# A change to a kernel

A Trainium2 kernel in raw Bass. Each change is traced through the code before it is run; then its result is given, and at the end why.

## The inputs

From the reference program:

~~~python
D_MODEL = 1024
BATCH = 1
SEQ = 256
DEPTH = 1
NSA_HEADS = 8
NSA_KV_GROUPS = 2
NSA_HPG = NSA_HEADS // NSA_KV_GROUPS
NSA_HEAD_DIM = 64
CMP_LEN = 32
CMP_STRIDE = 16
CMP_HIDDEN = 256
SEL_BLOCK = 64
SEL_TOP_N = 16
N_LOCAL_SEL = 2
WINDOW = 512
Q_BLOCK = 128
RET_HEADS = 4
RET_QK_DIM = 128
RET_V_DIM = 256
RET_CHUNK = 128
ROPE_BASE = 10000.0
REL_BUCKETS = 32
REL_MAX_DIST = 128
N_GROUPS = 4
EXPERTS_PER_GROUP = 8
N_EXPERTS = N_GROUPS * EXPERTS_PER_GROUP
EXPERT_TOP_K = 2
EXPERT_FF = 256
EPS = 1e-6
NSA_Q_W = NSA_HEADS * NSA_HEAD_DIM
NSA_KV_W = NSA_KV_GROUPS * NSA_HEAD_DIM
RET_QK_W = RET_HEADS * RET_QK_DIM
RET_V_W = RET_HEADS * RET_V_DIM
SPLITS = (NSA_Q_W, 6 * NSA_KV_W, 3 * NSA_HEADS, RET_QK_W, RET_QK_W, RET_V_W, RET_V_W, D_MODEL, D_MODEL)
IN_PROJ_W = NSA_Q_W + 6 * NSA_KV_W + 3 * NSA_HEADS + 2 * RET_QK_W + 2 * RET_V_W + 2 * D_MODEL
kernel_name = 'hybrid_nsa_retention_hmoe_block'
_drawn_inputs = setup_inputs
def setup_inputs(seed: int = 0) -> dict:
    key = jax.random.key(seed)
    ks = jax.random.split(key, 24)
    f32 = jnp.float32
    def nrm(k, shape, scale):
        return jax.random.normal(k, shape, f32) * scale
    D = D_MODEL
    return {
        'x': nrm(ks[0], (BATCH, SEQ, D), 1.0),
        'rel_bias': nrm(ks[1], (REL_BUCKETS, NSA_HEADS), 0.5),
        'norm_mix': 1.0 + nrm(ks[2], (DEPTH, D), 0.01),
        'w_in': nrm(ks[3], (DEPTH, D, IN_PROJ_W), D ** -0.5),
        'cmp_pos_k': nrm(ks[4], (DEPTH, CMP_LEN, NSA_HEAD_DIM), 0.1),
        'cmp_k_w1': nrm(ks[5], (DEPTH, CMP_LEN * NSA_HEAD_DIM, CMP_HIDDEN), (CMP_LEN * NSA_HEAD_DIM) ** -0.5),
        'cmp_k_w2': nrm(ks[6], (DEPTH, CMP_HIDDEN, NSA_HEAD_DIM), CMP_HIDDEN ** -0.5),
        'cmp_pos_v': nrm(ks[7], (DEPTH, CMP_LEN, NSA_HEAD_DIM), 0.1),
        'cmp_v_w1': nrm(ks[8], (DEPTH, CMP_LEN * NSA_HEAD_DIM, CMP_HIDDEN), (CMP_LEN * NSA_HEAD_DIM) ** -0.5),
        'cmp_v_w2': nrm(ks[9], (DEPTH, CMP_HIDDEN, NSA_HEAD_DIM), CMP_HIDDEN ** -0.5),
        'ret_norm': 1.0 + nrm(ks[10], (DEPTH, RET_V_W), 0.01),
        'w_nsa_up': nrm(ks[11], (DEPTH, NSA_Q_W, D), NSA_Q_W ** -0.5),
        'w_ret_up': nrm(ks[12], (DEPTH, RET_V_W, D), RET_V_W ** -0.5),
        'w_out': nrm(ks[13], (DEPTH, D, D), D ** -0.5),
        'norm_ffn': 1.0 + nrm(ks[14], (DEPTH, D), 0.01),
        'w_router_group': nrm(ks[15], (DEPTH, D, N_GROUPS), D ** -0.5),
        'b_router_group': nrm(ks[16], (DEPTH, N_GROUPS), 0.01),
        'w_router_expert': nrm(ks[17], (DEPTH, D, N_EXPERTS), D ** -0.5),
        'b_router_expert': nrm(ks[18], (DEPTH, N_EXPERTS), 0.01),
        'moe_w_gate': nrm(ks[19], (DEPTH, N_EXPERTS, D, EXPERT_FF), D ** -0.5),
        'moe_w_up': nrm(ks[20], (DEPTH, N_EXPERTS, D, EXPERT_FF), D ** -0.5),
        'moe_w_down': nrm(ks[21], (DEPTH, N_EXPERTS, EXPERT_FF, D), EXPERT_FF ** -0.5),
        'norm_final': 1.0 + nrm(ks[22], (D,), 0.01),
    }
def setup_inputs(seed=0):
    import zlib
    import numpy as np
    out = dict(_drawn_inputs(seed))
    spreads = {}
    factors = {'norm_mix': 3.205,
     'cmp_pos_k': 23.311,
     'ret_norm': 37.26,
     'b_router_group': 40.152,
     'b_router_expert': 32.336,
     'norm_final': 180.055,
     'cmp_pos_v': 63.527,
     'norm_ffn': 8.0}
    for name, (base, spread) in spreads.items():
        noise = np.random.default_rng([zlib.crc32(name.encode()), seed]).standard_normal(out[name].shape)
        drawn = base * np.exp(spread * noise) if base else spread * noise
        out[name] = jnp.asarray(drawn.astype(out[name].dtype))
    for name, factor in factors.items():
        out[name] = (out[name] * factor).astype(out[name].dtype)
    return out
~~~

## The kernel

This version passes the check below. Parts that the changes do not touch are left out, as marked.

~~~python
from contextlib import ExitStack
import numpy as np
import concourse.bass as bass
from concourse import mybir
F32 = mybir.dt.float32
U32 = mybir.dt.uint32
ALU = mybir.AluOpType
ACT = mybir.ActivationFunctionType
AX = mybir.AxisListType.X
P = 128
D, S = 1024, 256
KT = D // P
TT = S // P
# ... lines 14 to 19 left out
RH, RQ, RV = 4, 128, 256
NG, EPG, NE, FF = 4, 8, 32, 256
EPS = 1e-6
C = 32
BE = P // C
NB = NE // BE
ROUNDS = S // C
# ... lines 27 to 29 left out
COLS = dict(q=0, kv=512, ga=1280, qr=1304, kr=1816, vr=2328, gr=3352, gate_a=4376, gate_r=5400)
# ... lines 31 to 41 left out
def shape_tables():
# ... lines 43 to 50 left out
    half = RQ // 2
    inv = (np.float32(10000.0) ** (-np.arange(half, dtype=np.float32) / np.float32(half))).astype(np.float32)
# ... lines 53 to 65 left out
    fold = np.tile(np.eye(C, dtype=np.float32), (P // C, 1))
    packed = np.concatenate([ident, mc, hm, io, rot, dec, tri, fold, io + np.float32(MEMBER)], 1)
    return dict(buckets=buckets, packed=np.ascontiguousarray(packed))
# ... lines 69 to 72 left out
C_ROT = C_IO + NE
# ... lines 74 to 76 left out
C_IOM = C_FOLD + C
C_END = C_IOM + C
# ... lines 79 to 89 left out
END_JOBS = [("urX", 3), ("urV", 4), ("urZ", 5), ("urW", 7), ("mT00", 2), ("mT01", 1), ("out0", 6), ("mT11", 0), ("out1", 5),
            ("mT10", 2), ("x2T00", 1), ("out2", 4), ("x2T01", 3), ("route0T", 2), ("route0", 0), ("out3", 1), ("x2T10", 2), ("out4", 3),
            ("pos0", 1), ("x2T11", 0), ("route1", 0), ("x2T12", 2), ("pos1", 2), ("counts", 2)]
PIECES = dict(out0=(0, 0, 512), out1=(0, 512, 1024), out2=(1, 0, 512), out3=(1, 512, 768), out4=(1, 768, 1024))
TURNED = dict(x2T00=("out0", 0, 4), x2T01=("out1", 4, 8), x2T10=("out2", 0, 4), x2T11=("out3", 4, 6), x2T12=("out4", 6, 8))
NTH = dict(vr=1, gr=2, ga=3, gb=4, un=5, ur=6)
BATCH_C = ["GU.c", "HT.c", "WT.c"]
# ... lines 97 to 104 stand in the diff
NBANK = 8
PLACE = {}
LAST_N = [0] * NBANK
_i = 0
for _job in JOBS:
    if isinstance(_job, tuple):
        _job, _b = _job
# ... lines 112 to 122 left out
DENSE = {b: (sum(list(BLOCK_COLS.values())[:i]), n) for i, (b, n) in enumerate(BLOCK_COLS.items())}
LAST_USE = dict(kv0="vs", kv1="vwg", q="qT1", qr="qr1", kr="kr1", w1k="hpk", w1v="hpv", vr0="vrW", vr1="vrW",
                gr0="grW", gr1="grW", ga0="gaW", ga1="gaW", gb0="gbW", gb1="gbW")
def build(nc, a, out):
    with ExitStack() as ctx:
        def sb(name, shape, dt=F32):
            return ctx.enter_context(nc.sbuf_tensor(name, shape, dt))
        def sem(name):
            return ctx.enter_context(nc.semaphore(name))
        bank = [ctx.enter_context(nc.psum_tensor(f"bank{i}", [P, 512], F32)) for i in range(NBANK)]
        full = [sem(f"full{i}") for i in range(NBANK)]
        emptied = [sem(f"emptied{i}") for i in range(NBANK)]
        def ps(job):
            return bank[PLACE[job][0]]
# ... lines 137 to 161 left out
        def early_small(rows, *shape):
# ... lines 163 to 166 left out
            return v.rearrange(f"p ({' '.join(names)}) -> p {' '.join(names)}", **dict(zip(names, shape)))
# ... lines 168 to 179 left out
        def small(*shape):
# ... lines 181 to 184 left out
            return v.rearrange(f"p ({' '.join(names)}) -> p {' '.join(names)}", **dict(zip(names, shape)))
# ... lines 186 to 210 left out
        late = sb("late", [P, 16])
# ... lines 212 to 223 left out
        nffn = cst[:, C_ROT:C_ROT + D]
# ... lines 225 to 230 left out
        fold = cst[:, C_FOLD:C_FOLD + C]
        iota = cst[:, C_IO:C_IO + NE]
        iota_member = cst[:, C_IOM:C_IOM + C]
# ... lines 234 to 254 left out
        o_sb = nsa[:, 1024:2048].rearrange("p (h n) -> p h n", h=2)
        m1 = cst[:, C_ROT + D:C_ROT + D + 512]
        hide = st[:, :].rearrange("p (f s) -> p f s", f=2)
        h2T = nsa[:, 0:1024].rearrange("p (k t) -> p k t", k=KT)
        xe = Tb[:, :].rearrange("p (t d) -> p t d", t=TT)
        final = pair_a[:, 0:2048].rearrange("p (t d) -> p t d", t=TT)
        squared = pair_a[:, 2048:4096].rearrange("p (t d) -> p t d", t=TT)
        xw = first_steps[:, :, 0:S]
        first_queries = first_steps[:, :, S:S + 512]
        x_squared = cst[:, C_ROT + D:C_ROT + D + 512]
# ... lines 265 to 275 left out
        s_brow, s_out, s_rep = sem("bias_rows_stored"), sem("out_stored"), sem("bias_table_repeated")
# ... lines 277 to 279 left out
        s_rs, s_rstd = sem("variance_ready"), sem("rstd_ready")
# ... lines 281 to 302 left out
        s_hch = sem("expert_vector_chain")
        s_P1, s_P6, s_P7 = sem("first_product"), sem("sixth_product"), sem("seventh_product")
        s_P1_kept, s_P6_read, s_P7_read = sem("first_product_kept"), sem("sixth_product_read"), sem("seventh_product_read")
        s_T1, s_T2, s_T3, s_T4 = (sem(f"weight_sum{i}") for i in range(1, 5))
        s_swished = sem("gate_quarter_swished")
        s_S, s_aS, s_rS = sem("h_sums"), sem("attention_sums"), sem("retention_sums")
        s_ga, s_gb = sem("attention_gate_tanh"), sem("retention_gate_tanh")
# ... lines 310 to 315 stand in the diff
                return pair_b[:, :]
            i = BLOCKS.index(block)
            return ring[:, (i % NSLOT) * SLOT:(i % NSLOT + 1) * SLOT]
        def loaded(block):
            if block == "out1":
                return s_out1, 16
            i = BLOCKS.index(block)
# ... lines 323 to 339 left out
        def weights_of(group):
            return dict(un=("upn",), ur=("upr0", "upr1")).get(group, (group + "0", group + "1"))
        def results(group):
# ... lines 343 to 345 left out
            return v[:, 0, 0:512], v[:, 0, 512:D], v[:, 1, 0:512], v[:, 1, 512:D]
# ... lines 347 to 352 left out
        GU = [b.rearrange("p (k j n) -> p k j n", k=2, j=BE)
              for b in (pair_a[:, :], slots[0], slots[1], slots[3], slots[2], pair_b[:, :], spare[:, :])]
        down_pairs = (pair_c[:, :], pair_d[:, :], nsa[:, 2048:6144], pair_e[:, :], pair_f[:, :])
        nf = cst[:, C_ROT:C_ROT + D]
        first_down = (nsa[:, 1024:2048], nf)
        extra_down = cst[:, C_ROT + D:C_ROT + 2 * D]
# ... lines 359 to 361 left out
        def down_home(i):
            return down_pairs[i // 2][:, i % 2 * 2 * D:(i % 2 + 1) * 2 * D]
        def down_half(i, h):
            return down_home(i)[:, h * D:(h + 1) * D]
# ... lines 366 to 381 left out
        def place(seg, job, r, b=0):
            i = SEG[seg].index(job)
            k = (i + SEG_BANK0[seg]) % 4
            base = LAST_N[k] + i // 4
            if seg != "first":
                base += SEG_N["first"][k]
            if seg == "last":
                base += (NB - 1) * SEG_N["body"][k]
            return k, r * ROUND_N[k] + b * SEG_N["body"][k] + base
        def step_full(*at):
            k, n = place(*at)
            return full[k], n + 1
        def step_out(*at):
            k, n = place(*at)
            return emptied[k], n + 1
        def piece_used(r, b, i):
            if i < PIECES_GU - 1:
                return s_used, (r * NB + b) * (PIECES_GU - 1) + i + 1
            return step_full("body", "GU.c", r, b)
# ... lines 401 to 404 left out
        def rounds(eng, body, name):
            left, ahead = body(0)
            more, over = f"{name}_more_rounds", f"{name}_rounds_over"
            eng.br_cond(left < 2, on_true=over, on_false=more).branch_hint(ahead)
            with nc.body(more, valid_engines=[eng.engine]):
                with eng.Fori(1, ROUNDS) as r:
                    with eng.If(r < left):
                        body(r)
# ... lines 413 to 415 left out
        def _(sp):
# ... lines 417 to 421 left out
            for i, ks in enumerate(FIRST):
# ... lines 423 to 425 left out
                w = slice(KT + ks[0] * (S + 512) if i else 0, KT + (ks[-1] + 1) * (S + 512))
# ... lines 427 to 440 left out
            def down_row(e, h=None):
# ... lines 442 to 445 left out
                at = e % 2 * 2 * D + (h or 0) * D
                return down_v[e // 2:e // 2 + 1].rearrange("e p n -> (e p) n")[:, at:at + (2 * D if h is None else D)]
            def first_gu(e):
                load_gu(e % NGU, e % BE, e - e % BE)
            def gu_half(e, k):
                w = slice(k * 2 * D, (k + 1) * 2 * D)
# ... lines 452 to 460 left out
            def round_dw(j, b):
# ... lines 462 to 466 left out
                first = j // 2
                row = down_v[first:NE // 2 - BE // 2 + first + 1][bass.ds(b * (BE // 2), 1)].rearrange("e p n -> (e p) n")
                sp.dma_start(down_home(j + BE), row[:, j % 2 * 2 * D:(j % 2 + 1) * 2 * D]).then_inc(s_dw_round[j], 16)
# ... lines 470 to 485 left out
            def vec(dst, src, s):
                sp.dma_start(dst, src.rearrange("(a n) -> a n", a=1).broadcast_to((P, D))).then_inc(s, 16)
# ... lines 488 to 531 left out
            def reload_dw(b):
                sp.wait_ge(*step_full("body", "O1.c", 0, b - 2))
# ... lines 534 to 542 left out
            def first_round():
# ... lines 544 to 548 left out
                for b in range(3, NB):
                    for j in range(BE - 1 if b == NB - 1 else BE):
                        reload_gu(b * BE + j)
                    if b == NB - 1:
                        e = NE - 1
                        sp.wait_ge(*piece_used(0, (e - NGU) // BE, (e - NGU) % BE))
                        home, source = GU[e % NGU].rearrange("p k j n -> p (k j n)"), expert(gate_up_v, BE - 1, NE - BE)
                        sp.dma_start(home[:, 0:2 * D], source[:, 0:2 * D]).then_inc(s_first_step, 16)
                        sp.dma_start(home[:, 2 * D:4 * D], source[:, 2 * D:4 * D]).then_inc(s_gu[e % NGU], 16)
                    reload_dw(b)
            def one_round(r):
# ... lines 560 to 566 stand in the diff
                    round_dw(j, 0)
                with sp.Fori(0, NB - 1) as b:
                    for j in range(BE):
                        sp.wait_ge(*piece_used(r, b, j))
                        load_gu(j, j, b * BE + BE)
                    sp.wait_ge(*step_full("body", "O1.c", r, b))
# ... lines 573 to 584 stand in the diff
            pool.memset(ones[:, :], 1.0).then_inc(s_ones, 1)
            pool.wait_ge(s_ms, 1)
            def rstd(n, col):
                pool.wait_ge(s_rs, n)
                pool.tensor_tensor(st[:, col + 32:col + 34], st[:, col:col + 2],
                                   late[:, 10:11].broadcast_to((P, 2)), ALU.pow).then_inc(s_rstd, 1)
            pool.memset(relb[:, :], 1.0).then_inc(s_relone, 1)
# ... lines 592 to 598 left out
            pool.tensor_tensor(route_fold, ident[:, ROUTE_ROWS[0]], ident[:, ROUTE_ROWS[1]], ALU.add).then_inc(s_fold, 1)
# ... lines 600 to 604 left out
            for i in range(2):
                for g in range(GROUPS):
                    win = X[:, i, g, :].rearrange("p (c u two) -> p u c two", u=8, two=2)
                    for hi in range(2):
                        ins = pool.tensor_tensor(Xb[:, i, 8 * hi:8 * hi + 8, g, 0:NCMP], win[:, :, hi:hi + NCMP, 0],
                                                 vecT[:, 24 + 16 * i + 8 * hi:32 + 16 * i + 8 * hi].unsqueeze(2).broadcast_to((P, 8, NCMP)), ALU.add)
# ... lines 611 to 619 left out
            link(pool.tensor_scalar(hid2[:, :], hid2[:, :], 0.044715, 1.0, ALU.mult, ALU.add))
            pool.tensor_tensor(hid2[:, :], hid2[:, :], hid[:, :], ALU.mult).then_inc(s_garg, 1)
            pool.wait_ge(s_th, 1)
            link(pool.tensor_scalar(hid2[:, :], hid2[:, :], 1.0, 1.0, ALU.mult, ALU.add))
            link(pool.tensor_tensor(hid2[:, :], hid2[:, :], hid[:, :], ALU.mult))
            for n in range(2):
                for g in range(GROUPS):
                    c0 = 64 + n * 32 + g * 16
                    ins = pool.tensor_copy(hidv[:, n, g * 64:(g + 1) * 64].rearrange("p (h c) -> p h c", h=4),
                                           hid2[:, c0:c0 + 16].unsqueeze(1).broadcast_to((P, 4, 16)))
# ... lines 630 to 632 left out
            def weighted(piece):
                t, c0, c1 = PIECES[piece]
                pool.wait_ge(*piece_ready(piece))
                pool.tensor_tensor(xe[:, t, c0:c1], x[:, t, c0:c1], nffn[:, c0:c1], ALU.mult).then_inc(s_xr, 1)
            def router_rstd(t):
                pool.wait_ge(s_rs, 6 + t)
                pool.tensor_tensor(st[:, 36 + t:37 + t], st[:, 4 + t:5 + t], late[:, 10:11], ALU.pow).then_inc(s_rstd, 1)
            pool.wait_ge(s_nffn, 16)
            weighted("out0")
            weighted("out1")
            router_rstd(0)
            weighted("out2")
            weighted("out3")
            weighted("out4")
            router_rstd(1)
            for t in range(TT):
                pool.wait_ge(s_rs, 8 + t)
                pool.tensor_tensor(late[:, 2 + t:3 + t], late[:, t:t + 1], late[:, 10:11], ALU.pow).then_inc(s_rstd, 1)
        @block.tensor
        def _(pe):
            def begin(job):
# ... lines 654 to 656 left out
                return bank[b]
# ... lines 658 to 662 left out
            def mm(o, l, r, s, e):
                return nc.tensor.matmul(o, l, r, start=s, stop=e)
            def features(job, block, c0s, n=512):
                o = begin(job)
                pe.wait_ge(*loaded(block))
                for i, c0 in enumerate(c0s):
                    for k in range(KT):
                        if job == "kvcT" and i == 0 and k % 2 == 0:
                            pe.wait_ge(s_h, k // 2 + 1)
                        ins = mm(o[:, i * S:(i + 1) * S], cols(block, n)[:, k, c0:c0 + P], hT[:, k, :], k == 0, k == KT - 1)
                done(job, ins)
            def tokens(job, block, ts, c0, w, n=512, h=hT):
                o = begin(job)
                pe.wait_ge(*loaded(block))
                for i, t in enumerate(ts):
                    for k in range(KT):
                        ins = mm(o[:, i * w:(i + 1) * w], h[:, k, t * P:(t + 1) * P], cols(block, n)[:, k, c0:c0 + w],
                                 k == 0, k == KT - 1)
                done(job, ins)
            def product(o, l, r, first=True, last=True, ks=None):
                n = l.shape[1]
                for k in ks or range(n):
                    ins = nc.tensor.matmul(o, l[:, k, :], r[:, k, :], start=first and k == 0, stop=last and k == n - 1, skip_group_check=True)
                return ins
            def transposes(job, srcs):
                o = begin(job)
                for i, s in enumerate(srcs):
                    ins = nc.tensor.transpose(o[:, i * P:(i + 1) * P], s, ident)
                done(job, ins)
            def scores(t, pr):
# ... lines 693 to 695 left out
                for b in range(2):
                    for i in range(2):
                        rows = slice(i * HD, (i + 1) * HD)
                        ins = mm(os[i][:, b * S:b * S + w], qT[rows, pr, t * P:(t + 1) * P],
# ... lines 700 to 1058 left out
            o2 = begin("out2")
# ... lines 1060 to 1067 left out
            o3 = begin("out3")
# ... lines 1069 to 1072 left out
            o4 = begin("out4")
# ... lines 1074 to 1084 left out
            def add(q, l, r, s, e, w=512):
                return nc.tensor.matmul(bank[4 + q][:, 0:w], l, r, start=s, stop=e, skip_group_check=True)
            def steps(seg, r, b, weights):
                def start(job):
                    k, n = place(seg, job, r, b)
                    pe.wait_ge(emptied[k], n)
                    return bank[k]
                def end(job, ins):
                    ins.then_inc(full[place(seg, job, r, b)[0]], 1)
                def out(job):
                    pe.wait_ge(*step_out(seg, job, r, b))
# ... lines 1096 to 1101 left out
                def gather_part(n, t, h, o):
                    ins = gather_steps(t, o, 4 * h, 4 * h + 4)
                    if t == 1:
                        ins.then_inc(full[place("body", f"G{h}.n", 0)[0]], 1)
                def gather(n):
                    g0 = start("G0.n")
# ... lines 1108 to 1111 left out
                    f0 = start("F0.n")
                    gather_steps(0, f0, 0, 2)
                    if isinstance(r, int):
                        g1 = start("G1.n")
# ... lines 1116 to 1120 left out
                    end("F0.n", gather_steps(1, f0, 0, 2))
                    end("G0.n", gather_steps(1, g0, 2, 4))
                    if not isinstance(r, int):
                        out("F0.n")
                        gather_rest(n)
                def gather_rest(n):
                    o = bank[place("first", "G1.n", r)[0]]
                    if not isinstance(r, int):
                        start("G1.n")
# ... lines 1130 to 1136 left out
                def weight_transposes(n):
# ... lines 1138 to 1141 left out
                    end(f"WT.c", ins)
                def gate_up():
                    o = start("GU.c")
                    for i in range(PIECES_GU):
                        w, _, wait, _ = weights[i]
                        halved = seg == "last" and isinstance(r, int) and i == PIECES_GU - 1
                        if not halved:
                            pe.wait_ge(*wait)
                        first = seg == "body" and isinstance(b, int) and b == 0
                        if first and i == 0:
                            pe.wait_ge(*step_out("first", "F0.n", r))
                        elif first and i == 1:
                            pe.wait_ge(*step_out("first", "G0.n", r))
                        elif i % 2 == 0:
                            if first:
                                gather_rest(n)
                                counts()
                            pe.wait_ge(*step_out("body", f"G{i // 2}.n", r, (NB - 1 if seg == "last" else b) - 1))
                        for k in range(2):
                            if halved:
                                pe.wait_ge(*(wait if k else (s_first_step, 16)))
                            for j in range(BE):
                                ins = mm(o[j * C:(j + 1) * C, :], hg[:, 2 * i + k, j * C:(j + 1) * C], w[:, k, j, :],
                                         i == 0 and k == 0, i == PIECES_GU - 1 and k == 1)
                            if first and i == 0 and k == 0:
# ... lines 1167 to 1169 left out
                    end("GU.c", ins)
                def turn_hidden():
# ... lines 1172 to 1175 left out
                    end("HT.c", ins)
                def down(h):
                    o = start(f"O{h}.c")
                    for j in range(BE):
                        pe.wait_ge(*weights[j][3][h])
                    for f in range(2):
                        for j in range(BE):
                            ins = mm(o[j * C:(j + 1) * C, :], hide[:, f, j * C:(j + 1) * C],
                                     weights[j][1][h][:, f, :], f == 0, f == 1)
                    end(f"O{h}.c", ins)
                def combine(h):
                    out(f"O{h}.c")
                    for t in range(TT):
                        ins = add(2 * t + h, selWT[:, t * P:(t + 1) * P], o_sb[:, h, :], False, False)
                n = r * NB + (NB - 1 if seg == "last" else b)
                if seg == "first":
                    gather(n)
                    return
                if seg == "last":
                    pe.wait_ge(s_nf, 16)
                    for h in range(2):
                        o = start(f"NF{h}.c")
                        end(f"NF{h}.c", mm(o[:, :], ones[0:1, :], nf[0:1, h * 512:(h + 1) * 512], True, True))
                gate_up()
                if seg == "body":
                    gather_half(n + 1, 0)
                turn_hidden()
                if seg == "body":
                    gather_half(n + 1, 1)
                weight_transposes(n)
                out("HT.c")
                if seg == "body":
                    down(0)
                    down(1)
                    out("WT.c")
# ... lines 1211 to 1232 stand in the diff
                    down_piece(q, 1, o)
# ... lines 1234 to 1248 stand in the diff
                    for j in range(BE):
                        if isinstance(r, int):
                            e = b * BE + j
                            i = e % NGU
                            gu = e // NGU + 1 + extra_loads(i, e >= NGU)
                            downs, waits = zip(*[down_of(e, h) for h in range(2)])
                        else:
# ... lines 1256 to 1260 left out
                steps("first", r, 0, None)
                if isinstance(r, int):
                    for b in range(NB - 1):
                        steps("body", r, b, weights(b))
                    left = rounds_left(pe)
                    steps("last", r, 0, weights(NB - 1))
                    return left
                with pe.Fori(0, NB - 1) as b:
                    steps("body", r, b, weights(b))
                steps("last", r, 0, weights(NB - 1))
            rounds(pe, one_round, "tensor")
        @block.scalar
        def _(act):
# ... lines 1274 to 1278 left out
            def copy(job, dst, src, scale=1.0):
                freed(job, nc.scalar.activation(dst, src, ACT.Copy, scale=scale))
# ... lines 1281 to 1302 left out
            nc.scalar.activation(sg[:, :, :], vwin[:, :, P:P + 24], ACT.Tanh, scale=0.5).then_inc(s_sg, 1)
            act.wait_ge(s_ms, 2)
            for i, nm in enumerate(("cmp_k_w2", "cmp_v_w2")):
# ... lines 1306 to 1313 left out
            def exps(h):
                act.wait_ge(s_neg, h + 1)
                for t in range(TT):
                    for b in range(2):
                        p = prob[:, h % 4, b, t * P:(2 * t + 1) * P] if t == 0 else prob[:, h % 4, b, P:384]
                        ins = nc.scalar.activation(p, p, ACT.Exp, bias=mneg[:, t, h, b:b + 1],
                                                   accum_out=sums[:, t, h, b:b + 1])
# ... lines 1321 to 1327 left out
            def swish(t, n):
# ... lines 1329 to 1334 left out
                nc.scalar.activation(dst, src, ACT.Tanh, scale=0.5).then_inc(s_gt, 1)
# ... lines 1336 to 1357 left out
            nc.scalar.activation(hid2[:, :], hid2[:, :], ACT.Tanh, scale=0.7978845608028654).then_inc(s_th, 1)
# ... lines 1359 to 1362 left out
            for g in range(GROUPS):
                for r in range(2):
                    nc.scalar.activation(Kc[r * HD:(r + 1) * HD, g, r, :], o[r * HD:(r + 1) * HD, g * 16:(g + 1) * 16],
                                         ACT.Copy, scale=0.5).then_inc(s_ac, 1)
# ... lines 1367 to 1391 left out
            def gate_tanh(group, q):
                dst = {"ga": gate_a, "gb": gate_b}[group][:, q // 2, q % 2 * 512:q % 2 * 512 + 512]
                s = {"ga": s_ga, "gb": s_gb}[group]
                if q == 0:
                    ins = nc.scalar.activation(dst, take(f"{group}X")[:, :], ACT.Tanh, scale=0.5)
# ... lines 1397 to 1401 left out
                nc.scalar.activation(dst, results(group)[q], ACT.Tanh, scale=0.5).then_inc(s, 1)
# ... lines 1403 to 1426 left out
            def squares(i, piece):
                t, c0, c1 = PIECES[piece]
                act.wait_ge(*piece_ready(piece))
                if i > 0:
                    act.wait_ge(s_sq, i)
                nc.scalar.activation(x_squared[:, 0:c1 - c0], x[:, t, c0:c1], ACT.Square, scale=D ** -0.5,
                                     accum_out=st[:, 204 + i:205 + i]).then_inc(s_sq, 1)
# ... lines 1434 to 1440 left out
            def normed(t):
                act.wait_ge(s_rstd, 6 + t)
                act.wait_ge(s_xr, (2, 5)[t])
                nc.scalar.activation(xe[:, t, :], xe[:, t, :], ACT.Copy, scale=st[:, 36 + t:37 + t]).then_inc(s_xn, 1)
            def seed(q):
                act.wait_ge(*is_emptied(("out2", "out1", "out0", "urW")[q]))
                for piece, (t, c0, c1) in PIECES.items():
                    if (t, c0 // 512) == divmod(q, 2):
                        act.wait_ge(*piece_ready(piece))
                nc.scalar.activation(bank[4 + q][:, :], x[:, q // 2, (q % 2) * 512:(q % 2 + 1) * 512], ACT.Copy).then_inc(s_seed, 1)
            def exps_router(t):
                act.wait_ge(s_rm, 2 * t + 1)
                nc.scalar.activation(rt[:, t, 108:109], rt[:, t, 48:49], ACT.Copy, scale=-1.0).then_inc(s_ra, 1)
                act.wait_ge(s_ra, 2 * t + 1)
                nc.scalar.activation(rt[:, t, 110:114], rt[:, t, 40:44], ACT.Exp, bias=rt[:, t, 108:109],
                                     accum_out=rt[:, t, 109:110]).then_inc(s_re, 1)
                act.wait_ge(s_rm, 2 * t + 2)
                nc.scalar.activation(rt[:, t, 115:116], rt[:, t, 96:97], ACT.Copy, scale=-1.0).then_inc(s_ra, 1)
                act.wait_ge(s_ra, 2 * t + 2)
                nc.scalar.activation(rt[:, t, 106:107], rt[:, t, 97:98], ACT.Exp, bias=rt[:, t, 115:116]).then_inc(s_re, 1)
            squares(0, "out0")
            turned("x2T00")
            squares(1, "out1")
# ... lines 1464 to 1469 left out
            squares(2, "out2")
# ... lines 1471 to 1473 left out
            squares(3, "out3")
            turned("x2T11")
            exps_router(0)
            squares(4, "out4")
# ... lines 1478 to 1481 left out
            def steps(seg, r, b):
                def out_of(job, dst, src=slice(0, 512)):
                    k, _ = place(seg, job, r, b)
                    act.wait_ge(*step_full(seg, job, r, b))
                    nc.scalar.activation(dst, bank[k][:, src], ACT.Copy).then_inc(emptied[k], 1)
                def gathered():
                    out_of("G0.n", hg[:, 0:4, :].rearrange("p k s -> p (k s)"))
                def tanh():
                    act.wait_ge(*step_full(seg, "GU.c", r, b))
                    nc.scalar.activation(hid_e, bank[place(seg, "GU.c", r, b)[0]][:, 0:FF], ACT.Tanh, scale=0.5).then_inc(s_tanh, 1)
                if seg == "first":
                    out_of("F0.n", hg[:, 0:2, :].rearrange("p k s -> p (k s)"), slice(0, 2 * P))
                    return
                if seg == "body" and isinstance(b, int) and b == NB - 2:
                    act.wait_ge(*step_full("body", "O0.c", 0, NB - 3))
                    act.dma_start(nf[0:1, :], a["norm_final"].rearrange("(a n) -> a n", a=1)).then_inc(s_nf, 16)
                if seg == "last":
                    for h in range(2):
                        out_of(f"NF{h}.c", nf[:, h * 512:(h + 1) * 512])
                tanh()
                if seg == "body":
                    gathered()
                out_of("HT.c", hide.rearrange("p f s -> p (f s)"), slice(0, 2 * P))
# ... lines 1505 to 1510 stand in the diff
                    for b in range(NB - 1):
                        steps("body", r, b)
                    left = rounds_left(act)
                    steps("last", r, 0)
                    return left
# ... lines 1516 to 1528 stand in the diff
                nc.scalar.activation(final[:, t, 0:512], final[:, t, 0:512], ACT.Copy, scale=late[:, 2 + t:3 + t]).then_inc(s_fq, 1)
            act.wait_ge(s_fq, TT)
            act.dma_start(out[0, P:2 * P, 0:512], final[:, 1, 0:512]).then_inc(s_out, 16)
        @block.vector
        def _(dve):
            chain = [0]
# ... lines 1535 to 1552 left out
            for t in range(TT):
                dve.wait_ge(s_x[t], 16)
                ins = V.tensor_tensor_reduce(gr[:, t, :], x[:, t, :], x[:, t, :], 1.0, 0.0, ALU.mult, ALU.add,
                                             st[:, 200 + t:201 + t])
            link(ins)
            tsc(st[:, 0:2], st[:, 200:202], 1.0 / D, EPS, ALU.mult, ALU.add).then_inc(s_rs, 1)
# ... lines 1559 to 1569 left out
            def rotate(nm, s, i, turns):
# ... lines 1571 to 1576 left out
                lo, hi = slice(0, 64), slice(64, P)
# ... lines 1578 to 1580 left out
                V.tensor_tensor(q, q, tmp, ALU.add).then_inc(s_rot, 1)
# ... lines 1582 to 1600 left out
            def left_sums(v, s, sums):
                a11, a12, a21, a22 = left(v)
                V.tensor_tensor(s[0], a21, a22, ALU.add).then_inc(sums, 1)
# ... lines 1604 to 1634 left out
            def fifth_product(group):
# ... lines 1636 to 1638 left out
                freed(f"{group}Z", V.tensor_tensor(c22, o[:, :], c21, ALU.add))
                o = take(f"{group}V")
                dve.wait_ge(*is_emptied(f"{group}Z"))
                freed(f"{group}V", V.tensor_tensor(c12, o[:, :], c22, ALU.add))
            def sixth_product(group):
# ... lines 1644 to 1646 left out
                V.tensor_tensor(c12, ps(f"{group}W")[:, :], c12, ALU.add).then_inc(s_P6_read, 1)
            def seventh_product(group):
                c22 = results(group)[3]
                dve.wait_ge(s_P7, NTH[group])
                V.tensor_tensor(c22, ps(f"{group}W")[:, :], c22, ALU.add).then_inc(s_P7_read, 1)
# ... lines 1652 to 1741 left out
            def swish(t, n):
# ... lines 1743 to 1748 left out
                else:
                    V.scalar_tensor_tensor(g, g, 1.0, y[:, t, n * 512:(n + 1) * 512], ALU.add, ALU.mult).then_inc(s_swished, 1)
# ... lines 1751 to 1772 left out
            def retained(t, hp):
# ... lines 1774 to 1781 left out
                tsc(st[:, 8 + 4 * i:10 + 4 * i], st[:, 120:124].rearrange("p (a b) -> p b a", b=2)[:, 1, :], EPS, None,
                    ALU.add, ALU.bypass).then_inc(s_rs, 1)
# ... lines 1784 to 1845 left out
            def merge(t, n):
                w = slice(n * 512, n * 512 + 512)
                V.tensor_tensor(gate_a[:, t, w], gate_a[:, t, w], gate_b[:, t, w], ALU.add).then_inc(s_mrg, 1)
# ... lines 1849 to 1883 left out
            def residual(piece):
                t, c0, c1 = PIECES[piece]
# ... lines 1886 to 1889 left out
            def partial_variance():
                dve.wait_ge(s_sq, 4)
                link(V.scalar_tensor_tensor(st[:, 200:201], st[:, 206:207], EPS, st[:, 207:208], ALU.add, ALU.add))
            def variance(t):
                dve.wait_ge(s_sq, (2, 5)[t])
                if t == 0:
                    ins = V.scalar_tensor_tensor(st[:, 4:5], st[:, 204:205], EPS, st[:, 205:206], ALU.add, ALU.add)
                else:
                    ins = V.tensor_tensor(st[:, 5:6], st[:, 200:201], st[:, 208:209], ALU.add)
                ins.then_inc(s_rs, 1)
            def places(t):
                o = take(f"pos{t}")
                V.tensor_tensor(selG[:, t, :, :], iota_member.unsqueeze(1).broadcast_to((P, BE, C)),
                                o[:, 0:BE].unsqueeze(2).broadcast_to((P, BE, C)), ALU.is_equal).then_inc(s_sel, 1)
                freed(f"pos{t}", tsc(posm[:, t, :], o[:, 0:NE], -MEMBER, None, ALU.add, ALU.bypass))
                dve.wait_ge(*is_emptied(f"pos{t}"))
            def batch_cols(v, t, c):
                return v[:, t, bass.ds(c * BE, BE)].unsqueeze(2).broadcast_to((P, BE, C))
            def chosen(m, t, c):
                V.tensor_tensor(selG[:, t, :, :], iota[:, 0:C].unsqueeze(1).broadcast_to((P, BE, C)),
                                batch_cols(posm, t, c), ALU.is_equal).then_inc(s_sel, 1)
            def router(t):
# ... lines 1912 to 1915 left out
                freed(f"route{t}", V.scalar_tensor_tensor(rt[:, t, 8:44], o[:, 0:NE + NG], st[:, 36 + t:37 + t], rbias[:, :], ALU.mult, ALU.add))
# ... lines 1917 to 1921 left out
                link(V.scalar_tensor_tensor(masked, rt[:, t, 60:64].unsqueeze(2).broadcast_to((P, NG, EPG)), NEG, le, ALU.mult, ALU.add))
# ... lines 1923 to 1928 left out
                V.tensor_tensor(comb1[:, t, :], onehot[:, t, 0, :], onehot[:, t, 1, :], ALU.add).then_inc(s_member, 1)
# ... lines 1930 to 1943 left out
            def count_rounds():
# ... lines 1945 to 1947 left out
                link(tsc(nround[:, 8:16], iota[:, 0:ROUNDS], -float(C), nround[:, 0:1], ALU.mult, ALU.add))
                link(tsc(nround[:, 8:16], nround[:, 8:16], 0.0, None, ALU.is_gt, ALU.bypass))
                link(V.tensor_reduce(nround[:, 1:2], nround[:, 8:16], AX, ALU.add))
                V.tensor_copy(nround_i[:, :], nround[:, 1:2]).then_inc(s_nr, 1)
            def routing_weights():
                dve.wait_ge(s_re, 4)
                link(tsc(rt[:, :, 107:108], rt[:, :, 106:107], 1.0, None, ALU.add, ALU.bypass))
# ... lines 1955 to 1961 left out
                for t in range(TT):
                    ins = V.scalar_tensor_tensor(comb[:, t, :], onehot[:, t, 1, :], rt[:, t, 121:122], comb[:, t, :], ALU.mult, ALU.add)
                link(ins)
            def steps(seg, r, b):
                n = r * NB + b
                def out_of(job, dst, src=slice(0, 512)):
                    k, _ = place(seg, job, r, b if seg == "body" else 0)
                    dve.wait_ge(*step_full(seg, job, r, b if seg == "body" else 0))
                    V.tensor_copy(dst, bank[k][:, src]).then_inc(emptied[k], 1)
                def gathered():
                    out_of("G1.n", hg[:, 4:8, :].rearrange("p k s -> p (k s)"))
                def hidden():
                    dve.wait_ge(s_tanh, n + 1)
                    k, _ = place(seg, "GU.c", r, b if seg == "body" else 0)
                    V.scalar_tensor_tensor(hid_e, hid_e, 1.0, bank[k][:, 0:FF], ALU.add, ALU.mult).then_inc(s_hch, 1)
                    dve.wait_ge(s_hch, n + 1)
                    V.tensor_tensor(hid_e, hid_e, bank[k][:, FF:2 * FF], ALU.mult).then_inc(emptied[k], 1)
# ... lines 1979 to 1986 left out
                if seg == "first":
                    if not isinstance(r, int):
                        V.tensor_scalar(posm[:, :, :], posm[:, :, :], -float(C), None, ALU.add, ALU.bypass).then_inc(s_shift, 1)
# ... lines 1990 to 1992 left out
                    out_of("G0.n", hg[:, 2:4, :].rearrange("p k s -> p (k s)"), slice(0, 2 * P))
# ... lines 1994 to 2000 left out
                if seg == "body":
                    dve.wait_ge(s_w, n + 1)
                    select(b + 1)
                hidden()
                if seg == "body":
                    gathered()
                    dve.wait_ge(*step_full(seg, "WT.c", r, b))
                    select_weights(n + 1, b + 1)
                    out_of("O1.c", o_sb[:, 1, :])
# ... lines 2010 to 2017 stand in the diff
                    for b in range(NB - 1):
                        steps("body", r, b)
                    left = rounds_left(dve)
                    steps("last", r, NB - 1)
                    return left
# ... lines 2023 to 2046 stand in the diff
def expert_rows(gate, up, down):
    def by_row(w):
        return w[0].reshape(NB, BE, KT // 2, 2, P, FF).transpose(0, 2, 4, 3, 1, 5)
    gate_up = np.stack([by_row(gate), by_row(up)], 5).reshape(NE, P, 2 * KT * FF)
    halves = down[0].reshape(NE, FF // P, P, 2, D // 2).transpose(0, 3, 2, 1, 4).reshape(NE, 2, P, D)
    last = down[0][NE - BE:].reshape(BE, FF // P, P, 2, 2, 256).transpose(4, 1, 3, 2, 0, 5)
    halves[NE - BE:] = last.reshape(BE, 2, P, D)
    pairs = halves.reshape(NE // 2, 2, 2, P, D).transpose(0, 3, 1, 2, 4).reshape(NE // 2, P, 4 * D)
    pairs[0] = np.concatenate([halves[0].reshape(-1), halves[1].transpose(1, 0, 2).reshape(-1)]).reshape(P, 4 * D)
    return dict(moe_gate_up=gate_up, moe_down=pairs)
def columns(x, w_qr, norm_mix, norm_ffn, ret_norm, pos_k, pos_v):
# ... lines 2058 to 2062 left out
    return dict(first_steps=steps, vec_cols=np.concatenate(rows, 0).T)
W_IN = dict(kv0=(512, 1024), kv1=(1024, 1304), q=(0, 512), qr=(1304, 1816), kr=(1816, 2328), vr0=(2328, 2840), vr1=(2840, 3352),
            gr0=(3352, 3864), gr1=(3864, 4376), ga0=(4376, 4888), ga1=(4888, 5400), gb0=(5400, 5912), gb1=(5912, 6424))
def dense_rows(w_in, w1k, w1v, nsa_up, ret_up, w_out):
    whole = dict(w1k=(w1k, 0, 16), w1v=(w1v, 0, 16), upn=(nsa_up, 0, 4), upr0=(ret_up, 0, 4), upr1=(ret_up, 4, 8))
    made = []
    for b in DENSE:
        if b in W_IN:
            w, k0, k1, c0, c1 = w_in, 0, KT, *W_IN[b]
        elif b in ("out0", "out1"):
            c0 = 512 * int(b[3])
            w, k0, k1, c1 = w_out, 0, KT, c0 + 512
        else:
            w, k0, k1 = whole[b]
            c0, c1 = 0, w.shape[2]
        if b == "out1":
            made.append(w[0][:, c0:c1].reshape(KT, P, 2, 256).transpose(1, 2, 0, 3).reshape(P, -1))
            continue
        made.append(w[0][k0 * P:k1 * P, c0:c1].reshape(k1 - k0, P, c1 - c0).transpose(1, 0, 2).reshape(P, -1))
    return dict(dense=np.concatenate(made, 1))
def kernel(**inputs):
# ... lines 2084 to 2089 left out
    w_qr = inputs["w_in"][0][:, slice(*W_IN["qr"])]
    tables.update(columns(inputs["x"], w_qr, *(inputs[n] for n in ("norm_mix", "norm_ffn", "ret_norm", "cmp_pos_k", "cmp_pos_v"))))
# ... lines 2092 to 2096 left out
    out = nc.dram_tensor("out_0", (1, S, D), F32, kind="ExternalOutput").ap()
# ... lines 2098 to 2100 left out
~~~

## The check

Each version is built for the chip and then run in the instruction-level simulator with its race detector on. The run must end, and the outputs must be finite and agree with the reference within bounds. A version can fail by a data race, a semaphore race, a deadlock, NaN or inf, wrong values, a read of memory that it has not written, or a refusal by the build. The simulator fills memory that was never written with NaN and refuses most reads of bytes that still belong to an earlier tile. The race detector takes semaphore waits and drains, with what follows from them, as order. Queue order serves between TensorE's matmuls and transposes, except in the row-tile case below; on another engine it does not order a compute instruction's write after an earlier compute instruction's read, whatever the distance. It also counts as data races, when nothing orders them, two engines on one PSUM bank and 32-partition quadrant, reads included; two matmuls from different row tiles of one tiling mode into one bank and quadrant; and two Pool instructions in which different Q7 cores both read or both write the same 16 partitions, the cores being counted from each operand's start partition. A wait on an engine's compute instruction covers its earlier compute instructions. Most reads of SBUF or PSUM bytes last written under another tensor's name are refused, padding included.

## Change 1, to the kernel above

~~~diff
--- before.py
+++ after.py
@@ -97,8 +97,9 @@
 PIECES_GU = KT // 2
 ROUTE_ROWS = (slice(0, NG + NE), slice(64, 64 + NG + NE))
 FINAL_C = ["NF0.c", "NF1.c"]
-SUMMED = ((0, 0), (1, 0), (0, 1), (1, 1))
-SEG = dict(first=["G0.n", "F0.n", "G1.n"], body=BATCH_C + ["G0.n", "O0.c", "G1.n", "O1.c"], last=FINAL_C + BATCH_C + [f"O{q}.c" for q in range(4)])
+SUMMED = [(t, half, columns, part) for half, columns, part in ((0, slice(0, 512), 4), (1, slice(0, 256), 6), (1, slice(256, 512), 11))
+          for t in range(2)]
+SEG = dict(first=["G0.n", "F0.n", "G1.n"], body=BATCH_C + ["G0.n", "O0.c", "G1.n", "O1.c"], last=FINAL_C + BATCH_C + [f"O{q}.c" for q in range(5)])
 SEG_BANK0 = dict(first=len(BATCH_C) % 4, body=0, last=0)
 SEG_N = {s: [sum((i + SEG_BANK0[s]) % 4 == b for i in range(len(js))) for b in range(4)] for s, js in SEG.items()}
 ROUND_N = [SEG_N["first"][b] + (NB - 1) * SEG_N["body"][b] + SEG_N["last"][b] for b in range(4)]
@@ -310,6 +311,7 @@
         s_member = sem("members_added")
         s_half_used = sem("first_step_of_first_piece_used")
         s_M, s_seed, s_sum, s_fsq = sem("membership_ready"), sem("sums_seeded"), sem("sums_complete"), sem("final_squares")
+        s_part, s_lastsq = sem("mean_squares_but_last_piece"), sem("last_squares")
         s_xnf, s_fin, s_fq = sem("final_weighted"), sem("right_half_ready"), sem("left_half_ready")
         def slot(block):
             if block == "out1":
@@ -560,7 +562,7 @@
                 if isinstance(r, int):
                     first_round()
                     return rounds_left(sp)
-                sp.wait_ge(*step_full("last", "O3.c", r - 1))
+                sp.wait_ge(*step_out("last", "O4.c", r - 1))
                 for j in range(BE):
                     load_gu(j, j, 0)
                 for j in range(BE):
@@ -573,12 +575,15 @@
                     for j in range(BE):
                         round_dw(j, b + 1)
             rounds(sp, one_round, "sync")
+            sp.wait_ge(s_fin, 1)
+            sp.dma_start(out[0, 0:P, 512:768], final[:, 0, 512:768]).then_inc(s_out, 16)
             sp.wait_ge(s_fq, 1)
             sp.dma_start(out[0, 0:P, 0:512], final[:, 0, 0:512]).then_inc(s_out, 16)
-            for t in range(TT):
-                sp.wait_ge(s_fin, t + 1)
-                sp.dma_start(out[0, t * P:(t + 1) * P, 512:D], final[:, t, 512:D]).then_inc(s_out, 16)
-            sp.wait_ge(s_out, 64)
+            sp.wait_ge(s_fin, 2)
+            sp.dma_start(out[0, 0:P, 768:D], final[:, 0, 768:D]).then_inc(s_out, 16)
+            sp.wait_ge(s_fin, 3)
+            sp.dma_start(out[0, P:2 * P, 512:D], final[:, 1, 512:D]).then_inc(s_out, 16)
+            sp.wait_ge(s_out, 80)
         @block.gpsimd
         def _(pool):
             pool.memset(late[:, 10:11], -0.5).then_inc(s_ms, 1)
@@ -1211,22 +1216,21 @@
                     combine(0)
                     combine(1)
                     return
-                def final_sums(q, ts=range(TT)):
-                    w = slice(q % 2 * 256, q % 2 * 256 + 256)
-                    out(f"O{q}.c")
-                    for t in ts:
+                def final_sums(q, c0=0, c1=256):
+                    w = slice(q % 2 * 256 + c0, q % 2 * 256 + c1)
+                    for t in range(TT):
                         ins = nc.tensor.matmul(bank[4 + 2 * t + q // 2][:, w], selWT[:, t * P:(t + 1) * P], o_sb[:, q // 2, w],
                                                start=False, stop=True, skip_group_check=True)
-                        if q % 2:
+                        if q and c1 == 256:
                             ins.then_inc(s_sum, 1)
-                def down_piece(q, f, o):
+                def down_piece(q, f, o, c0=0, c1=256):
                     homes, waits = weights[2 * (q % 2) + f][1], weights[2 * (q % 2) + f][3]
                     pe.wait_ge(*waits[q // 2])
                     w = homes[q // 2].rearrange("p k n -> p (k n)").rearrange("p (j n) -> p j n", j=BE)
                     for j in range(BE):
-                        ins = mm(o[j * C:(j + 1) * C, 0:256], hide[:, f, j * C:(j + 1) * C], w[:, j, :], f == 0, f == 1)
+                        ins = mm(o[j * C:(j + 1) * C, 0:c1 - c0], hide[:, f, j * C:(j + 1) * C], w[:, j, c0:c1], f == 0, f == 1)
                     if f == 1:
-                        end(f"O{q}.c", ins)
+                        end(f"O{q + c0 // 128}.c", ins)
                 def down_quarter(q):
                     o = start(f"O{q}.c")
                     down_piece(q, 0, o)
@@ -1234,15 +1238,25 @@
                 down_quarter(0)
                 down_quarter(1)
                 out("WT.c")
+                out("O0.c")
                 final_sums(0)
+                o2 = start("O2.c")
+                down_piece(2, 0, o2)
+                out("O1.c")
                 final_sums(1)
-                down_quarter(2)
-                o3 = start("O3.c")
-                down_piece(3, 0, o3)
-                final_sums(2, (0,))
-                down_piece(3, 1, o3)
-                final_sums(2, (1,))
-                final_sums(3)
+                down_piece(2, 1, o2)
+                out("O2.c")
+                final_sums(2)
+                o3, o4 = start("O3.c"), start("O4.c")
+                down_piece(3, 0, o3, 0, 128)
+                down_piece(3, 0, o4, 128, 256)
+                down_piece(3, 1, o3, 0, 128)
+                down_piece(3, 1, o4, 128, 256)
+                pe.wait_ge(s_fsq, r * 4 + 4)
+                out("O3.c")
+                final_sums(3, 0, 128)
+                out("O4.c")
+                final_sums(3, 128, 256)
             def one_round(r):
                 def weights(b):
                     ws = []
@@ -1505,6 +1519,14 @@
                 out_of("WT.c", selWT[:, :], slice(0, S))
                 if seg == "body":
                     out_of("O0.c", o_sb[:, 0, :])
+                else:
+                    for i in range(4):
+                        act.wait_ge(s_sum, r * 6 + i + 1)
+                        squares(i).then_inc(s_fsq, 1)
+            def squares(i):
+                t, h, w, part = SUMMED[i]
+                return nc.scalar.activation(squared[:, t, h * 512 + w.start:h * 512 + w.stop], bank[4 + 2 * t + h][:, w], ACT.Square,
+                                            scale=D ** -0.5, accum_out=late[:, part + t:part + t + 1])
             def one_round(r):
                 steps("first", r, 0)
                 if isinstance(r, int):
@@ -1516,13 +1538,12 @@
                 with act.Fori(0, NB - 1) as b:
                     steps("body", r, b)
                 steps("last", r, 0)
-                act.wait_ge(s_sum, r * 4 + 4)
+                act.wait_ge(s_sum, r * 6 + 6)
                 nc.scalar.activation(late[:, 9:10], ident[:, 0:1], ACT.Copy)
             rounds(act, one_round, "scalar")
-            for i, (t, h) in enumerate(SUMMED):
+            for i in (4, 5):
                 act.wait_ge(s_sum, i + 1)
-                nc.scalar.activation(squared[:, t, h * 512:(h + 1) * 512], bank[4 + 2 * t + h][:, :], ACT.Square, scale=D ** -0.5,
-                                     accum_out=late[:, 4 + 2 * t + h:5 + 2 * t + h]).then_inc(s_fsq, 1)
+                squares(i).then_inc(s_lastsq, 1)
             for t in range(TT):
                 act.wait_ge(s_xnf, t + 1)
                 act.wait_ge(s_rstd, 8 + t)
@@ -2010,8 +2031,13 @@
                 else:
                     for h in range(2):
                         dve.wait_ge(*step_out(seg, f"NF{h}.c", r, 0))
-                    for q in range(4):
+                    for q in range(3):
                         out_of(f"O{q}.c", o_sb[:, q // 2, q % 2 * 256:q % 2 * 256 + 256], slice(0, 256))
+                    for t in range(TT):
+                        dve.wait_ge(s_fsq, r * 4 + t + 1)
+                        V.tensor_tensor(final[:, t, 0:512], bank[4 + 2 * t][:, :], nf[:, 0:512], ALU.mult).then_inc(s_xnf, 1)
+                    out_of("O3.c", o_sb[:, 1, 256:384], slice(0, 128))
+                    out_of("O4.c", o_sb[:, 1, 384:512], slice(0, 128))
             def one_round(r):
                 steps("first", r, 0)
                 if isinstance(r, int):
@@ -2023,24 +2049,18 @@
                 with dve.Fori(0, NB - 1) as b:
                     steps("body", r, b)
                 steps("last", r, NB - 1)
-                dve.wait_ge(s_sum, r * 4 + 4)
+                dve.wait_ge(s_sum, r * 6 + 6)
                 V.memset(late[:, 8:9], 0.0)
             rounds(dve, one_round, "vector")
-            def weighted(t, h):
-                w = slice(h * 512, (h + 1) * 512)
-                return V.tensor_tensor(final[:, t, w], bank[4 + 2 * t + h][:, :], nf[:, w], ALU.mult)
-            def mean_square(t):
-                V.scalar_tensor_tensor(late[:, t:t + 1], late[:, 4 + 2 * t:5 + 2 * t], EPS, late[:, 5 + 2 * t:6 + 2 * t],
-                                       ALU.add, ALU.add).then_inc(s_rs, 1)
+            dve.wait_ge(s_fsq, 4)
+            V.scalar_tensor_tensor(late[:, 13:15], late[:, 4:6], EPS, late[:, 6:8], ALU.add, ALU.add).then_inc(s_part, 1)
+            dve.wait_ge(s_part, 1)
             for t in range(TT):
-                dve.wait_ge(s_fsq, t + 1)
-                weighted(t, 0).then_inc(s_xnf, 1)
-            for t in range(TT):
-                dve.wait_ge(s_fsq, 3 + t)
-                mean_square(t)
-            for t in range(TT):
+                dve.wait_ge(s_lastsq, t + 1)
+                V.tensor_tensor(late[:, t:t + 1], late[:, 13 + t:14 + t], late[:, 11 + t:12 + t], ALU.add).then_inc(s_rs, 1)
+            for t, c0, c1 in ((0, 512, 768), (0, 768, D), (1, 512, D)):
                 dve.wait_ge(s_rstd, 8 + t)
-                V.scalar_tensor_tensor(final[:, t, 512:D], bank[5 + 2 * t][:, :], late[:, 2 + t:3 + t], nf[:, 512:D],
+                V.scalar_tensor_tensor(final[:, t, c0:c1], bank[5 + 2 * t][:, c0 - 512:c1 - 512], late[:, 2 + t:3 + t], nf[:, c0:c1],
                                        ALU.mult, ALU.mult).then_inc(s_fin, 1)
 _INS = ["x", "rel_bias", "cmp_k_w2", "cmp_v_w2", "norm_ffn", "w_router_group", "b_router_group",
         "w_router_expert", "b_router_expert", "norm_final"]
~~~

### Trace

**Step 1. Hunks.**
- Tables: `SUMMED` becomes six (t, half, columns, part) entries. `SEG["last"]` grows to ten jobs, O0..O4.
- Semaphores: `s_part` and `s_lastsq` are added.
- SP: the round-start wait moves from full O3 to emptied O4. There are four output DMAs on SP and the total is 80.
- PE last segment: order of outs and sums, O3/O4 as 128-column halves, a wait on `s_fsq`.
- ACT: four squares per round inside the last segment and two after the rounds. A second `squares` is defined.
- DVE: O0..O2 out, two products into `final`, O3/O4 out; new mean-square arithmetic in `late` 4:8 and 11:15; three right-half pieces.

**Step 2. Job placement.** Last: NF0 bank 0, NF1 bank 1, GU 2, HT 3, WT 0, O0 1, O1 2, O2 3, O3 0, O4 1. The per-bank counts `SEG_N["last"]` are [3,3,2,2], and `i // 4` gives O3 and O4 ordinal 2. `ROUND_N` is derived from these counts, so later rounds start correctly. `end(f"O{q + c0 // 128}.c")` with q=3, c0=128 names O4, and with c0=0 it names O3.

**Step 3. Can two open groups harm each other?** O3 and O4 interleave f=0 and f=1, but in banks 0 and 1. The Trainium skill's PSUM page limits a start flag's clearing to one bank and the written quadrants. `start("O3.c")` waits for WT emptied, `start("O4.c")` for O0 emptied. Both were already waited for earlier by `out`.

**Step 4. Shapes.** O3: `w[:, j, 0:128]` into `o[..., 0:128]`; DVE copies 0:128 to `o_sb[:, 1, 256:384]`; `final_sums(3, 0, 128)` uses w=256:384. O4: 128:256 into 0:128, copied to 384:512, summed at 384:512. These agree, and the outputs start at partitions 0, 32, 64 and 96.

**Step 5. s_sum counts.** q=0 gives none, q=1 gives 1 and 2, q=2 gives 3 and 4, the first half of q=3 gives none because c1=128, and the second half gives 5 and 6. Six per round matches `r * 6 + i + 1` and `r * 6 + 6`.

**Step 6. PSUM banks 4..7.**
- ACT `squares(0)` reads bank 4 at s_sum 1, after PE's last write there this round. `squares(1)` reads bank 6 at 2.
- DVE reads bank 4 only after s_fsq 1 and bank 6 only after s_fsq 2, so ACT has left each.
- `squares(2)` and `squares(3)` read banks 5 and 7 at s_sum 3 and 4. PE writes those again only after `pe.wait_ge(s_fsq, r * 4 + 4)`.
- Next-round `combine(0)` writes banks 4 and 6. Does it wait for DVE's products? DVE issues them before the O3 copy, and PE took `out("O3.c")`; a wait on an engine's compute instruction covers its earlier compute instructions.
- `squares(4)` reads bank 5 at s_sum 5 and `squares(5)` reads bank 7 at 6. DVE's right-half reads follow both through s_lastsq 1 and 2.

No pair is left open.

**Step 7. Deadlock.** DVE needs s_fsq 2 before emptying O3. That needs s_sum 2 from `final_sums(1)`, which needs O1 emptied, and DVE has done so. `final_sums(2)` needs O2 emptied, which stands before DVE's s_fsq wait. PE's s_fsq 4 needs s_sum 3 and 4, already issued. ACT reaches its squares after WT out. There is no cycle.

**Step 8. Early use of pair_a in round 0.** `final` and `squared` alias pair_a, which is GU[0]. Does batch 7 use it? e=28 gives 28 % 7 = 0, so yes, as piece 0. ACT's first write waits for s_sum 1, after the PE gate-up matmuls, which themselves waited for the DMA. Experts 29..31 go to GU[1..3], so no later load targets pair_a in round 0. The down homes are pair_c, d, e, f and nsa 2048:6144, not pair_a.

**Step 9. pair_a in further rounds.** SP takes `step_out("last", "O4.c", r - 1)` and then `load_gu(j, j, 0)` writes all of pair_a for j=0. DVE's products precede the O4 copy, and `squares(0)` and `squares(1)` precede those products. What orders `squares(2)`, which writes pair_a 2560:2816, and `squares(3)`, which writes 3584:3840? PE waits for s_fsq 4 only after issuing the O3 and O4 matmuls; DVE waited for s_fsq only to r*4+2. The O4 copy can therefore complete while those two squares are pending, and no printed SP wait covers them. Inside `load_gu` the lines are left out. This is a genuine unordered write pair when `left` is 2 or more.

**Step 10. Does a second round run?** `rounds` branches to the end when `left < 2`. A round holds C=32 tokens per expert. There are 256 tokens with two experts each over 32 experts, 16 on average. The router logits come from norm_ffn scaled by 8, against bias noise near 0.3 to 0.4, so the biases skew the loads little. A maximum above 32 would be about four standard deviations for independent tokens; correlation between tokens could raise it. The drawn counts cannot be formed here. One round is the likelier case.

**Step 11. nf and late.** nf is written by ACT from NF0/NF1, and DVE waits for both `step_out`s before the products. `late` columns: parts 4+t, 6+t and 11+t, partials 13 and 14, -0.5 in column 10; all fit 16 columns. Partial = late4 + EPS + late6, then + late11, three disjoint column sets covering 1024. `dve.wait_ge(s_fsq, 4)` covers both partial pairs, s_part orders the same-engine read, and s_lastsq orders 11 and 12. In later rounds the s_sum 6r+6 wait carries s_fsq through PE. Any other user of 11:15 is in left-out lines.

**Step 12. Names.** The old `squares(i, piece)` is called before the new `def squares(i)` executes. The closure in `steps` runs only afterwards and finds the new one.

**Step 13. Outputs.** SP issues four DMAs and ACT one: 5 × 16 = 80. s_fin 1, 2, 3 match (0,512:768), (0,768:D), (1,512:D). The left half of tile 0 waits for s_fq 1. `act.wait_ge(s_xnf, t + 1)` is exact after one round, and after more it is covered through PE's `out("O3.c")`. s_rs still receives two increments, so 8+t holds in the Pool waits. Each DVE product has one PSUM tensor input.

**Step 14. Weighing.** The single-round path is ordered and arithmetically complete. The only fault found is the pair_a overlap of step 9, which needs an expert with more than 32 tokens. The riskiest access on the executed path is PE's write of banks 5 and 7 beside ACT's squares, closed by `pe.wait_ge(s_fsq, r * 4 + 4)`. The forecast is a pass, with a data race as the alternative should a second round run.

Verdict before the run: it passes the check (chance of passing: 72 in 100).

### Result

The version passed the check.

## Why change 1 passed

A near version failed with a data race:

~~~text
PsumBankConflict: PSUM bank conflict (core 0): DVE READ(bank4) and the earlier Activation READ(bank4) both use PSUM bank 4, partitions 0-31, and nothing orders them: the earlier instruction is Activation instruction #182 and engine DVE is only synchronized with Activation instructions through #181.
Prior Instruction I-3053 : ACT Activation wait:S[sums_complete]>=1 out=[dt.float32@hT_and_y_set+2048:[[4096, 128], [1, 512]], dt.float32@late_set+4:[[16, 128], [1, 1]]] in=[dt.float32@bank4_set:[[512, 128], [1, 512]], 0, 0.03125, 0] func=ActivationFunctionType.Square  update:S[final_squares]++1
[cut]
~~~

From that version to this one (the hunks that bear on the fault; 6 others are left out):

~~~diff
--- before.py
+++ after.py
@@ -1521,4 +1520,12 @@
                 if seg == "body":
                     out_of("O0.c", o_sb[:, 0, :])
+                else:
+                    for i in range(4):
+                        act.wait_ge(s_sum, r * 6 + i + 1)
+                        squares(i).then_inc(s_fsq, 1)
+            def squares(i):
+                t, h, w, part = SUMMED[i]
+                return nc.scalar.activation(squared[:, t, h * 512 + w.start:h * 512 + w.stop], bank[4 + 2 * t + h][:, w], ACT.Square,
+                                            scale=D ** -0.5, accum_out=late[:, part + t:part + t + 1])
             def one_round(r):
                 steps("first", r, 0)
@@ -1535,8 +1542,7 @@
                 nc.scalar.activation(late[:, 9:10], ident[:, 0:1], ACT.Copy)
             rounds(act, one_round, "scalar")
-            for i, (t, h, w, part) in enumerate(SUMMED):
+            for i in (4, 5):
                 act.wait_ge(s_sum, i + 1)
-                nc.scalar.activation(squared[:, t, h * 512 + w.start:h * 512 + w.stop], bank[4 + 2 * t + h][:, w], ACT.Square, scale=D ** -0.5,
-                                     accum_out=late[:, part + t:part + t + 1]).then_inc(s_fsq, 1)
+                squares(i).then_inc(s_lastsq, 1)
             for t in range(TT):
                 act.wait_ge(s_xnf, t + 1)
@@ -2029,9 +2035,8 @@
                         out_of(f"O{q}.c", o_sb[:, q // 2, q % 2 * 256:q % 2 * 256 + 256], slice(0, 256))
                     for t in range(TT):
-                        dve.wait_ge(s_sum, r * 6 + t + 1)
+                        dve.wait_ge(s_fsq, r * 4 + t + 1)
                         V.tensor_tensor(final[:, t, 0:512], bank[4 + 2 * t][:, :], nf[:, 0:512], ALU.mult).then_inc(s_xnf, 1)
-                    dve.wait_ge(s_piece, r + 1)
-                    V.tensor_copy(o_sb[:, 1, 256:384], bank[place(seg, "O3.c", r, 0)[0]][:, 0:128]).then_inc(s_pcopy, 1)
-                    out_of("O3.c", o_sb[:, 1, 384:512], slice(128, 256))
+                    out_of("O3.c", o_sb[:, 1, 256:384], slice(0, 128))
+                    out_of("O4.c", o_sb[:, 1, 384:512], slice(0, 128))
             def one_round(r):
                 steps("first", r, 0)
~~~

The easiest place to break is bank 4. ACT squares it, and DVE multiplies it by `nf` into `final`. Both engines only read, yet the stated check counts two engines on one bank and quadrant as a race, reads included. The Trainium skill's PSUM page says such reads also collide on the chip.

In this version ACT posts `squares(i).then_inc(s_fsq, 1)` inside the last segment. DVE takes `dve.wait_ge(s_fsq, r * 4 + t + 1)` before `bank[4 + 2 * t]`, so bank 4 follows the first square and bank 6 the second.

The near version had `dve.wait_ge(s_sum, r * 6 + t + 1)` there. ACT's square waited on the same sum, `sums_complete>=1`, so one PE increment released both engines. The message names the pair: a DVE read and ACT's Square (I-3053) on bank 4, partitions 0-31, with DVE synchronized only through ACT #181 while the square is #182.

Moving four squares from after the rounds into each last segment lets DVE wait there for the first two, which read banks 4 and 6. Banks 5 and 7 have their own guard, `pe.wait_ge(s_fsq, r * 4 + 4)`, before PE adds the last quarter (q = 3). What happens without that guard is not run.

The trace in hindsight. The forecast was right. Step 6 decided it: DVE reads bank 4 only after s_fsq 1 and bank 6 only after s_fsq 2, which is exactly what the near version lacks.

Step 10 is an estimate of expert counts, and step 9 rests partly on the left-out `load_gu`. Steps 9 and 14 name a second fault. By the printed lines this version has it: `step_out("last", "O4.c", r - 1)` does not cover squares 2 and 3, which write pair_a 2560:2816 and 3584:3840. It needs a second round. The pass settles the single-round order but not this doubt. Any left-out user of `late` 11:15, open in step 11, met no refusal.

To carry over. When a reader of a PSUM bank is moved earlier, check that it waits on the other reading engine's own increment, or on one that follows from it, and not only on the producer's increment that released both; reads of one bank and 32-partition quadrant by ACT and DVE collide too.
